# A change to a kernel

A Trainium2 kernel in raw Bass. Each change is traced through the code before it is run; then its result is given, and at the end why.

## The inputs

From the reference program:

~~~python
D_MODEL = 1024
BATCH = 1
SEQ = 512
DEPTH = 1
ROPE_THETA = 500000.0
EPS = 1e-6
Q_BLOCK = 128
A_HEADS = 8
A_KV_HEADS = 2
A_HEAD_DIM = 64
A_ROT_DIM = A_HEAD_DIM // 4
IDX_HEADS = 8
IDX_DIM = 64
IDX_ROT_DIM = IDX_DIM // 4
INDEX_TOPK_MAX = 256
B_HEADS = 8
B_Q_RANK = 256
B_KV_RANK = 128
B_NOPE_DIM = 64
B_ROPE_DIM = 32
B_V_DIM = 64
D_FF = 2816
CONV_WIDTH = 3
A_Q_W = A_HEADS * A_HEAD_DIM
A_KV_W = A_KV_HEADS * A_HEAD_DIM
IDX_Q_W = IDX_HEADS * IDX_DIM
B_OUT_W = B_HEADS * B_V_DIM
IN_SPLITS = [A_Q_W, A_KV_W, A_KV_W, IDX_Q_W, IDX_DIM, IDX_HEADS,
             B_Q_RANK, B_KV_RANK, B_ROPE_DIM, D_MODEL, D_MODEL]
IN_PROJ_W = int(sum(IN_SPLITS))
IN_OFFSETS = [int(o) for o in np.cumsum(IN_SPLITS)[:-1]]
N_META = 16
GRID_W = 64
HEAD_DIM = 64
BLOCK = 128
A_HEADS_2 = 4
NA_ROWS_MAX = 8
NA_COLS = 16
C_HEADS = 8
C_KV_HEADS = 2
WINDOW = 128
T5_BUCKETS = 32
T5_MAX_DIST = 128
N_BRANCH = 3
BRANCH_W = 512
A_COLS = 3 * A_HEADS_2 * 2 * HEAD_DIM
NEG = -1e30
def setup_inputs(seed=0):
    out = dict(first_inputs(seed))
    for name, value in second_inputs(seed + 1).items():
        if name != "x":
            out[name + "_2"] = value
    return out
def setup_inputs(seed=0):
    import zlib
    import numpy as np
    out = dict(_drawn_inputs(seed))
    spreads = {}
    factors = {'norm_mix_g': 3.638,
     'idx_k_norm_g': 4.987,
     'q_a_norm_g': 8.0,
     'kv_a_norm_g': 8.0,
     'norm_ffn_g': 3.201,
     'conv_b': 5.322,
     'lambda_q2_2': 4.402,
     'lambda_k2_2': 8.0,
     'subln_gain_2': 2.935,
     'sink_logits_2': 8.0,
     'norm_ffn2_2': 3.074}
    for name, (base, spread) in spreads.items():
        noise = np.random.default_rng([zlib.crc32(name.encode()), seed]).standard_normal(out[name].shape)
        drawn = base * np.exp(spread * noise) if base else spread * noise
        out[name] = __import__('jax').numpy.asarray(drawn.astype(out[name].dtype))
    for name, factor in factors.items():
        out[name] = (out[name] * factor).astype(out[name].dtype)
    return out
~~~

## The kernel

This version passes the check below. Parts that the changes do not touch are left out, as marked.

~~~python
from contextlib import ExitStack
import math
import numpy as np
import concourse.bass as bass
from concourse import mybir
P = 128
D = 1024
SEQ = 512
META = 16
T = META + SEQ
KT = D // P
D_FF = 2816
F_TILES = D_FF // P
HALF = F_TILES // 2
# ... lines 15 to 17 left out
NEG = -1e30
TAKEN = -3e38
LINE = 2 * T - 1
NEAR = T - 1
GRID_W = 64
# ... lines 23 to 25 left out
GRID = (2 * NA_ROWS - 1) * 127
# ... lines 27 to 42 left out
TILES = [(0, META)] + [(META + P * j, P) for j in range(SEQ // P)]
# ... lines 44 to 55 left out
    def turn(period, rot, rows, first=0):
# ... lines 57 to 84 left out
NORMS = {name: (KT, P, name not in ("norm_final_g", "final_norm_2"))
         for name in ("norm_mix_g", "norm_ffn_g", "norm_final_g", "norm_ffn1_2", "norm_mix_2", "norm_ffn2_2",
                      "final_norm_2")}
NORMS.update(idx_k_norm_g=(1, 64, False), q_a_norm_g=(2, P, True), kv_a_norm_g=(1, P, True))
# ... lines 89 to 98 left out
def norm_events(count, split, summed=False):
# ... lines 100 to 105 left out
BRANCHES = ("A2", "B2", "C2")
TURNS = [(name, i) for name in BRANCHES for i in range(4)]
def seen_tiles(t):
    return [k for k in range(1, 5) if abs(k - t) <= 1]
# ... lines 110 to 190 stand in the diff
def k_of_item(n):
# ... lines 192 to 202 stand in the diff
    return 4 * turn if turn <= 4 else 16 + 8 * (turn - 4)
def events(phase):
    kind = phase[0]
    if kind == "norm":
        count, _, split = NORMS[phase[1]]
        return 1, norm_events(count, split, phase[1] in SUMMED)
# ... lines 209 to 224 left out
    if kind == "mixers":
# ... lines 226 to 233 stand in the diff
        return 1, e
    if kind == "merge":
        e = {**items(1, 1), "table_in": 1}
# ... lines 237 to 241 left out
    if kind in ("proj_out", "down"):
# ... lines 243 to 252 left out
        self.engine, self.turn = engine, 0
    def enter(self, index):
        self.before, self.turn = {}, 0
# ... lines 256 to 259 left out
        self.turns, self.each = events(PHASES[index])
    def at(self, event, k):
        return self.turn * self.each.get(event, 0) + (self.before.get(event, 0) + k)
# ... lines 263 to 266 left out
        self.turn = 0
    def straight(self, turn, body):
        self.turn = turn
        body(turn)
        self.turn = 0
# ... lines 272 to 284 left out
def build(nc, A, out):
    with ExitStack() as ctx:
        def sb(name, shape, dt=F32):
            return ctx.enter_context(nc.sbuf_tensor(name, shape, dt))
# ... lines 289 to 296 left out
        raw = [sb(f"raw{s}", [P, HALF, P]) for s in range(2)]
        w_hi = [sb(f"w_hi{s}", [P, HALF, P], F32R) for s in range(2)]
        w_lo = [sb(f"w_lo{s}", [P, HALF, P], F32R) for s in range(2)]
        qbuf = sb("qbuf", [P, 2, T])
        kbuf = sb("kbuf", [P, 2, T])
        vT = sb("vT", [P, T])
        v_tok = sb("v_tok", [P, 5, P])
        probs = sb("probs", [P, 2, T])
# ... lines 305 to 311 stand in the diff
        const = sb("const", [P, 3 * P + 2 + GRID_W])
        ones = sb("ones", [P, P])
        gains = sb("gains", [P, 64])
# ... lines 315 to 321 stand in the diff
        cq_hi, cq_lo = hid_hi[:, 4:6, :], hid_lo[:, 4:6, :]
        ckv_hi, ckv_lo = hid_hi[:, 6:7, :], hid_lo[:, 6:7, :]
# ... lines 324 to 337 stand in the diff
        ping = [pt[:, b, 0:4, :].rearrange("p a b -> p (a b)") for b in range(2)]
        partner = flat(o_tok[:, :, :])[:, 0:SEQ]
# ... lines 340 to 355 left out
        lam_prod = kbuf[:, 1, 0:128].rearrange("p (a d) -> p a d", a=2)
        turns_f = pt[:, 0, 0:4, :].rearrange("p a b -> p (a b)")
# ... lines 358 to 370 stand in the diff
        near_dram = nc.dram_tensor("near_dram", (8, P, NEAR), F32)
        grids_dram = nc.dram_tensor("grids_dram", (8, GRID_W, GRID), F32)
        S = {name: ctx.enter_context(nc.semaphore(name)) for name in EVENTS}
# ... lines 374 to 392 left out
        branch = {"A1": by_rows(A["w_branch_a"]), "B1": by_rows(A["w_branch_b"])}
# ... lines 394 to 397 left out
        def segs(blk):
            return [(META, SEQ)] if blk == 1 else [(0, T // 2), (T // 2, T // 2)]
        def span(ap, blk):
            return ap[:, META:T] if blk == 1 else ap.rearrange("p (s n) -> p s n", s=2)
        def banks(ps, first, blk, rows=slice(0, P)):
            return ps[rows, first, 0:SEQ] if blk == 1 else ps[rows, first:first + 2, 0:T // 2]
# ... lines 404 to 419 left out
        def _(sp):
# ... lines 421 to 435 left out
            def spread(a, length):
                return bass.AP(a.tensor, 0, [[0, P], [1, length]])
# ... lines 438 to 448 left out
            def bias_load(b):
                u = 2 * b if b < 16 else b + 16
                name, i, t, hh = place_of_unit(u)
# ... lines 452 to 459 stand in the diff
                                      [[GRID - 1, GRID_W], [127, NA_ROWS], [1, GRID_W]])
                        sp.dma_start(dst[GRID_W * r:GRID_W * (r + 1), META:T].rearrange("p (y c) -> p y c", y=NA_ROWS),
                                     src).then_inc(landed, 16)
                else:
                    head, seen = 2 * i + hh, seen_tiles(t)
                    x = META + P * (3 + seen[0] - t)
                    sp.dma_start(dst[:, META:META + P * len(seen)],
                                 bass.AP(lines_dram, (head + 4) * (P * LINE) + (x + P - 1),
                                         [[LINE - 1, P], [1, P * len(seen)]])).then_inc(landed, 16)
                    sp.dma_start(dst[:, 0:META], bass.AP(near_dram, head * (P * NEAR) + (P * (4 - t) + P - 1),
                                                         [[NEAR - 1, P], [1, META]])).then_inc(landed, 16)
# ... lines 471 to 568 left out
        def _(pool):
# ... lines 570 to 577 left out
            for index, ph in enumerate(PHASES):
# ... lines 579 to 581 left out
                    def add(i, first=False):
                        for s in range(2):
                            pool.wait_ge(S["sq_ready"], n.at("sq_ready", s + 1))
                            pool.wait_ge(S["sq_added"], n.at("sq_added", s))
                            if first and s == 0:
                                ins = pool.tensor_copy(square_sum[:, c0:T], probs[:, s, c0:T])
                            else:
                                ins = pool.tensor_tensor(square_sum[:, c0:T], square_sum[:, c0:T], probs[:, s, c0:T],
                                                         ALU.add)
                            ins.then_inc(S["sq_added"], 1)
                    n.straight(0, lambda i: add(i, True))
                    n.loop(1, 4, add)
                if ph == ("mixers",):
                    mask = columns.rearrange("p (a c) -> p a c", a=1).to_broadcast([P, NA_ROWS, GRID_W])
                    sums = 0
                    for what, j, *part in ORDER:
                        if what == "pair" and 16 <= j + 2 < 32:
# ... lines 599 to 605 stand in the diff
                            sums += 1
                            pool.wait_ge(S["y_done"], n.at("y_done", KT + sums))
                            total = merged[:, ITEMS[j][2], META:T]
                            pool.tensor_tensor(total, total, gate_of[ITEMS[j][2]], ALU.add).then_inc(S["added"], 1)
        @block.tensor
        def _(pe):
            n = Tally(pe)
            def item(slot, k, tiles, m, xh, xl, blk, x_ready=None):
                pe.wait_ge(S[f"split{slot}"], n.at(f"split{slot}", k))
# ... lines 615 to 705 left out
            def mixers():
                def dense(j, first, end):
                    kind, name, at, tiles = ITEMS[j]
                    slot, k, wide = j % 2, k_of_item(j), kind in WIDE
                    if first == 0:
                        pe.wait_ge(S[f"split{slot}"], n.at(f"split{slot}", k))
                        pe.wait_ge(S[f"acc_free{slot}"], n.at(f"acc_free{slot}", k - 1))
# ... lines 713 to 720 stand in the diff
                            pe.wait_ge(S["xn_ready"], n.at("xn_ready", t + 1 - KT))
                        for w, x in ((w_hi, xh), (w_hi, xl), (w_lo, xh)):
                            for b, (c, size) in enumerate(segs(2 if wide else 1)):
                                mm = pe.matmul(acc[:, b if wide else slot, 0:size], w[slot][:, t, :], x[:, t, c:c + size],
                                               start=(t == 0 and w is w_hi and x is xh),
# ... lines 726 to 733 stand in the diff
                        for kind in ("kv" if name == "C2" else "k", "q"):
# ... lines 735 to 756 stand in the diff
                    if name == "A2":
# ... lines 758 to 776 stand in the diff
                    name, i = TURNS[turn]
# ... lines 778 to 795 stand in the diff
                        dense(j, *part)
                    elif what == "pair":
# ... lines 798 to 904 left out
        def _(act):
# ... lines 906 to 942 left out
                def exps(u):
                    b = u % 2
                    act.wait_ge(S["negm"], n.at("negm", u + 1))
                    if u >= 2:
                        act.wait_ge(S["rinv"], n.at("rinv", u - 1))
                    act.activation(probs[:, b, META:T], probs[:, b, META:T], ACT.Exp, bias=negm[:, b:b + 1],
                                   accum_out=rowsum[:, b:b + 1]).then_inc(S["probs"], 1)
# ... lines 950 to 998 left out
            def mixers(following):
                def take_item(j):
# ... lines 1001 to 1011 left out
                    elif kind == "kv":
# ... lines 1013 to 1015 left out
                        act.activation(span(vT[0:64, :], 2), banks(acc, 0, 2, slice(64, P)), ACT.Copy).then_inc(free, 1)
                    elif kind == "gate":
                        if name == "B2":
                            act.wait_ge(S["y_done"], n.at("y_done", at + 1))
                        elif name == "C2":
                            act.wait_ge(S["added"], n.at("added", at + 1))
                        act.activation(gate_of[at], acc[:, slot, :], ACT.Tanh, scale=0.5).then_inc(free, 1)
                    if j + 2 < len(ITEMS):
                        split_hi(slot, k + 1, ITEMS[j + 2][3])
                    else:
                        split_hi(slot, k + 1, following[slot])
                def exps(u):
# ... lines 1028 to 1040 stand in the diff
                    x, seen = TURNED["turn", v], columns_seen(name, t) // P
                    act.wait_ge(S["pt_full"], n.at("pt_full", x + 1))
# ... lines 1043 to 1080 stand in the diff
                        take_values(j)
                    elif what == "oturn":
                        take_outputs(j)
            for index, ph in enumerate(PHASES):
                n.enter(index)
                kind = ph[0]
                own, following = item_tiles(ph), more_tiles(index)
# ... lines 1088 to 1217 left out
        def _(dve):
# ... lines 1219 to 1291 left out
                    dve.tensor_scalar(negm[:, b:b + 1], mx[:, b:b + 1], -1.0, None, ALU.mult).then_inc(S["negm"], 1)
# ... lines 1293 to 1336 left out
            def mixers(following):
# ... lines 1338 to 1352 left out
                def score(u):
                    name, i, t, hh = place_of_unit(u)
                    b, load = u % 4, load_of_unit(u)
                    cols = slice(0, columns_seen(name, t))
                    if name == "B2":
                        dve.wait_ge(S["bias_ok"], n.at("bias_ok", u - 31))
                    else:
                        dve.wait_ge(S[f"bias_in{load % RING}"], n.at(f"bias_in{load % RING}", bias_landed(load)))
                    dve.wait_ge(S["s_full"], n.at("s_full", u // 2 + 1))
                    if u >= 4:
                        turned = TURNED["turn", (u - 4) // 2 if u - 4 < 32 else u - 20]
                        dve.wait_ge(S["pt_full"], n.at("pt_full", turned + 1))
# ... lines 1365 to 1425 stand in the diff
                    x, g = TURNED["oturn", turn], GAIN["subln_gain_2"]
                    if name == "A2":
                        dve.wait_ge(S["o_root"], n.at("o_root", i + 1))
# ... lines 1429 to 1454 stand in the diff
                        take_low(j)
            for index, ph in enumerate(PHASES):
                n.enter(index)
                kind = ph[0]
                own, following = item_tiles(ph), more_tiles(index)
                if kind == "setup":
# ... lines 1461 to 1467 left out
                    for b in range(3):
                        size = min(352, LINE - 352 * b)
# ... lines 1470 to 1636 left out
    arrays.update(c_square=square, c_onehot=onehot, c_band=band)
# ... lines 1638 to 1643 left out
~~~

## The check

Each version is built for the chip and then run in the instruction-level simulator with its race detector on. The run must end, and the outputs must be finite and agree with the reference within bounds. A version can fail by a data race, a semaphore race, a deadlock, NaN or inf, wrong values, a read of memory that it has not written, or a refusal by the build. The simulator fills memory that was never written with NaN and refuses most reads of bytes that still belong to an earlier tile.

## Change 1, to the kernel above

~~~diff
--- before.py
+++ after.py
@@ -110,81 +110,105 @@
 def columns_seen(name, t):
     return META + P * len(seen_tiles(t)) if name == "C2" else T
 def work_of_mixers():
-    items, order, slots = [], [], []
+    items, order = [], []
     def add(kind, name, index):
         items.append((kind, name, index, 4 if kind == "branch" else KT))
         return len(items) - 1
-    def whole(n):
-        order.append(("dense", n, 0, items[n][3]))
-    def spread(numbers, places):
+    def dense(n, first, end):
+        order.append(("dense", n, first, end))
+    def share(numbers, places):
         tiles = [(n, k) for n in numbers for k in range(items[n][3])]
         at, out = 0, []
         for j in range(places):
             end, mine = (j + 1) * len(tiles) // places, []
-            for n, k in tiles[at:end]:
+            while at < end:
+                n, k = tiles[at]
+                if mine and mine[-1][1] != n and j + 1 < places and {items[n][0], items[mine[-1][1]][0]} & set(WIDE):
+                    break
                 if mine and mine[-1][1] == n:
                     mine[-1] = ("dense", n, mine[-1][2], k + 1)
                 else:
                     mine.append(("dense", n, k, k + 1))
+                at += 1
             out.append(mine)
-            at = end
         return out
-    whole(add("k", "A2", 0))
-    whole(add("q", "A2", 0))
+    def values_of_turn(turn):
+        return range(4 * turn, 4 * turn + 4) if turn < 4 else range(8 * turn - 16, 8 * turn - 8)
+    def events_of(turn, name):
+        mine = values_of_turn(turn)
+        for v in mine:
+            more = None
+            if v + 1 < VALUES:
+                yield ("turn", v + 1)
+                yield None
+                q = (unit_of_value(v + 1)) // 2
+                if (v + 1 < 16 or v % 2 == 0) and q + 2 < PAIRS:
+                    more = ("pair", q + 2)
+            if more:
+                yield more
+                yield None
+            if v == mine[-1] and turn + 1 < len(TURNS):
+                following, j = TURNS[turn + 1]
+                if following != "C2" or j % 2 == 0:
+                    yield ("vturn", turn + 1)
+                    yield None
+            yield ("value", v)
+            yield None
+            if v == mine[0] and turn:
+                yield ("oturn", turn - 1)
+                yield None
+    n = [add(kind, "A2", 0) for kind in "kqv"]
+    dense(n[0], 0, KT)
+    dense(n[1], 0, KT)
     order.append(("pair", 0))
-    whole(add("v", "A2", 0))
-    order.append(("vturn", 0))
+    dense(n[2], 0, KT // 2)
+    order.append(("pair", 1))
+    dense(n[2], KT // 2, KT)
+    order.extend([("vturn", 0), ("turn", 0)])
+    started = False
     for turn, (name, i) in enumerate(TURNS):
         numbers = []
         if turn + 1 < len(TURNS):
             following, j = TURNS[turn + 1]
-            if following != "C2":
-                numbers += [add(kind, following, j) for kind in "kqv"]
-            else:
+            if following == "C2":
                 numbers += [add("kv", following, j)] if j % 2 == 0 else []
                 numbers.append(add("q", following, j))
+            else:
+                numbers += [add(kind, following, j) for kind in ("kqv" if turn == 0 else "qv")]
         before = BRANCHES[BRANCHES.index(name) - 1] if name != "A2" else None
         for m in (2 * i, 2 * i + 1):
             if before:
                 numbers.append(add("branch", before, m))
             numbers.append(add("gate", name, m))
-        last = turn + 1 == len(TURNS)
-        late = numbers.pop() if last else None
-        each = 3 if name == "A2" else 5
-        chunks = iter(spread(numbers, 4 * each + (1 if turn else 0) + (0 if last else 1)))
-        for t in range(4):
-            pair = 4 * turn + t
-            if pair + 1 < 4 * len(TURNS):
-                order.append(("pair", pair + 1))
-            order += next(chunks)
-            if t == 0 and turn:
-                order.append(("oturn", turn - 1))
-                order += next(chunks)
-            for v in ([pair] if name == "A2" else [2 * pair - 16, 2 * pair - 15]):
-                order.append(("turn", v))
-                order += next(chunks)
-                order.append(("value", v))
-                order += next(chunks)
-        if not last:
-            following, j = TURNS[turn + 1]
-            if following != "C2" or j % 2 == 0:
-                order.append(("vturn", turn + 1))
-            order += next(chunks)
-        else:
-            order.append(("oturn", turn))
-            whole(late)
-            for m in range(KT):
-                whole(add("branch", "C2", m))
+        if turn + 2 < 8:
+            numbers.append(add("k", *TURNS[turn + 2]))
+        sequence = ([] if started else [None, ("pair", 2)]) + list(events_of(turn, name))
+        started = True
+        chunks = iter(share(numbers, sequence.count(None)))
+        for e in sequence:
+            if e is None:
+                order.extend(next(chunks))
+            else:
+                order.append(e)
+    order.append(("oturn", len(TURNS) - 1))
+    for m in range(KT):
+        n = add("branch", "C2", m)
+        dense(n, 0, items[n][3])
     return items, order
-ITEMS, ORDER = work_of_mixers()
 PAIRS, VALUES = 48, 80
 UNITS = 2 * PAIRS
+WIDE = ("k", "v", "kv")
+def unit_of_value(v):
+    return 2 * v if v < 16 else v + 16
+ITEMS, ORDER = work_of_mixers()
 TURNED = {e: x for x, e in enumerate(e for e in ORDER if e[0] in ("turn", "vturn", "oturn"))}
-WIDE = ("k", "v", "kv")
+META_TURNED = {e: x for x, e in enumerate(e for e in ORDER if e[0] == "vturn" or
+                                          e[0] == "turn" and (e[1] < 16 or e[1] % 2 == 0))}
+TURN_LIST = list(TURNED)
+def meta_event(v):
+    return META_TURNED["turn", v if v < 16 else v // 2 * 2]
 def keys_at(name, i):
     return i // 2 if name == "C2" else i % 2
-def unit_of_value(v):
-    return 2 * v if v < 16 else v + 16
 def place_of_unit(u):
     name, i = TURNS[u // 8]
     return name, i, u // 2 % 4 + 1, u % 2
@@ -192,11 +216,15 @@
     return n // 2 + 1
 def pair_of_load(b):
     return b if b < 16 else (b + 16) // 2
-RING = 4
+RING, SLOT = 4, T + META
 def bias_landed(b):
-    return 16 * sum(1 if x < 16 else 2 for x in range(b % RING, b + 1, RING))
+    return 32 * (b // RING + 1)
 def load_of_unit(u):
     return u // 2 if u < 32 else u - 16
+def real_first(u):
+    return u < 64 and u % 2 == 0
+def places_in(u):
+    return (0, SEQ) if real_first(u) else (META, 0)
 def inverses(u):
     return u // 2 + 1 if u < 32 else u - 15
 def outputs_before(turn):
@@ -226,8 +254,9 @@
         e = items(len(ITEMS[0::2]), len(ITEMS[1::2]))
         count = {name: sum(x[0] == name for x in ORDER) for name in ("pair", "turn", "value", "vturn", "oturn")}
         gates, branches = (sum(x[0] == kind for x in ITEMS) for kind in ("gate", "branch"))
-        e.update(s_full=count["pair"], scored=UNITS, negm=UNITS, probs=UNITS, lam_step=16, mixed=32,
-                 pt_full=len(TURNED), pt_a=len(TURNED), pt_b=len(TURNED), o_full=VALUES, rinv=16 + 64, o_out=VALUES,
+        e.update(s_full=count["pair"], meta_scored=32, scored=UNITS, negm=UNITS, probs=UNITS, lam_step=16, mixed=32,
+                 pt_full=len(TURNED), pt_a=len(TURNED), meta_full=len(META_TURNED),
+                 meta_out=len(META_TURNED), o_low=len(TURNS), o_full=VALUES, rinv=16 + 64, o_out=VALUES,
                  sink_exp=32, sink_sum=32, squares_in=4, o_root=4, o_rstd=4, o_scaled=4, gate_ready=gates,
                  y_done=branches, added=16, bias_ok=32)
         e.update({f"bias_in{r}": bias_landed(max(b for b in range(80) if b % RING == r)) for r in range(RING)})
@@ -305,7 +334,7 @@
         pt = sb("pt", [P, 2, 5, P])
         o_tok = sb("o_tok", [P, 5, P])
         bias = sb("bias", [P, 2, 5, T])
-        aux = sb("aux", [P, 6 * SEQ + 32])
+        aux = sb("aux", [P, 7 * SEQ + 32])
         cos_a, sin_a = aux[:, 0:SEQ], aux[:, SEQ:2 * SEQ]
         cos_b, sin_b = aux[0:96, 2 * SEQ:3 * SEQ], aux[0:96, 3 * SEQ:4 * SEQ]
         index_sum = aux[:, 4 * SEQ:6 * SEQ].rearrange("p (j n) -> p j n", j=2)
@@ -315,7 +344,7 @@
         conv = sb("conv", [P, 4, 2 * F_TILES])
         small = sb("small", [P, 72])
         index_w = sb("index_w", [P, 4, 8])
-        stats = sb("stats", [P, 32])
+        stats = sb("stats", [P, 44])
         eye, turn_a, turn_b = const[:, 0:P], const[:, P:2 * P], const[0:96, 2 * P:2 * P + 96]
         freq_a, freq_b = const[:, 3 * P:3 * P + 1], const[0:96, 3 * P + 1:3 * P + 2]
         columns = const[:, 3 * P + 2:3 * P + 2 + GRID_W]
@@ -324,14 +353,18 @@
         o_hi, o_lo = hid_hi[:, 0:4, :], hid_lo[:, 0:4, :]
         outputs = {"A2": (hid_hi[:, 0:4, :], hid_lo[:, 0:4, :]), "B2": (hid_hi[:, 4:8, :], hid_lo[:, 4:8, :]),
                    "C2": (hid_hi[:, 0:4, :], hid_lo[:, 0:4, :])}
-        gate_of = ([bias[:, (RING + m) // 5, (RING + m) % 5, META:T] for m in range(6)] +
+        ring = bias[:, :, :, :].rearrange("p a b c -> p (a b c)")
+        bias_ring = [ring[:, r * SLOT:(r + 1) * SLOT] for r in range(RING)]
+        gate_of = ([ring[:, RING * SLOT + m * SEQ:RING * SLOT + (m + 1) * SEQ] for m in range(6)] +
                    [aux[:, 0:SEQ], aux[:, SEQ:2 * SEQ]])
         probs_2 = aux[:, 2 * SEQ:2 * SEQ + 2 * T].rearrange("p (b n) -> p b n", b=2)
         prob_of = [probs[:, 0, :], probs[:, 1, :], probs_2[:, 0, :], probs_2[:, 1, :]]
-        o_rows = aux[:, 2 * SEQ + 2 * T:3 * SEQ + 2 * T].rearrange("p (t d) -> p t d", t=4)
-        o_square = aux[:, 3 * SEQ + 2 * T:4 * SEQ + 2 * T].rearrange("p (t d) -> p t d", t=4)
+        o_rows_of = [aux[:, (2 + b) * SEQ + 2 * T:(3 + b) * SEQ + 2 * T].rearrange("p (t d) -> p t d", t=4) for b in range(2)]
+        o_square = aux[:, 4 * SEQ + 2 * T:5 * SEQ + 2 * T].rearrange("p (t d) -> p t d", t=4)
         values_of = [v_tok, o_tok]
-        bias_ring = [bias[:, r // 5, r % 5, :] for r in range(RING)]
+        meta_pairs = [pt[0:META, :, 0, :], raw[0][0:META, KT:KT + 2, :]]
+        def meta_of(v):
+            return meta_pairs[v // 2 % 2][:, v % 2, :]
         tmp = [pt[:, b, :, :].rearrange("p a b -> p (a b)")[:, 0:T] for b in range(2)]
         square_sum = vT[:, :]
         root, rstd = vT[:, :], flat(v_tok[:, :, :])[:, 0:T]
@@ -358,13 +391,17 @@
         mx, negm, rowsum, rinv = small[:, 0:2], small[:, 2:4], small[:, 4:6], small[:, 6:8]
         neg_lam, lam = small[:, 10:11], small[:, 12:16]
         sinks, max8 = small[:, 16:24], small[:, 26:34]
-        mx4, negm4, rowsum4, rinv4 = stats[:, 0:4], stats[:, 4:8], stats[:, 8:12], stats[:, 12:16]
-        sink_exp4, o_squares, o_root, o_rstd = stats[:, 16:20], stats[:, 20:24], stats[:, 24:28], stats[:, 28:32]
+        mx4, negm4, rowsum8, rinv8 = stats[:, 0:4], stats[:, 4:8], stats[:, 8:16], stats[:, 16:24]
+        sink_exp8, o_squares, o_root, o_rstd = stats[:, 24:32], stats[:, 32:36], stats[:, 36:40], stats[:, 40:44]
         eps = small[:, 34:35]
         posq_i, posq = small[:, 36:40].bitcast(I32), small[:, 40:44]
         table = small[0:32, 48:60]
         acc = ctx.enter_context(nc.psum_tensor("acc", [P, 4, 512], F32))
         sco = ctx.enter_context(nc.psum_tensor("sco", [P, 4, 512], F32))
+        turned_of = [acc[:, 2, :], sco[:, 3, :]]
+        meta_turned = sco[0:META, 1, 32:32 + 2 * P]
+        score_of = [sco[:, 0:2, :].rearrange("p a b -> p (a b)")[:, 0:T],
+                    sco[:, 1:3, :].rearrange("p a b -> p (a b)")[:, SEQ - META:2 * SEQ]]
         line_dram = nc.dram_tensor("line_dram", (2, 12, LINE), F32)
         rpb_dram = nc.dram_tensor("rpb_dram", (8, 15, 127), F32)
         lines_dram = nc.dram_tensor("lines_dram", (12, P, LINE), F32)
@@ -452,8 +489,9 @@
                 dst, landed = bias_ring[b % RING], S[f"bias_in{b % RING}"]
                 sp.wait_ge(S["scored"], n.at("scored", 2 * pair_of_load(b - RING) + 2 if b >= RING else 0))
                 if name == "A2":
-                    sp.dma_start(dst, bass.AP(lines_dram, i * (P * LINE) + (P * (4 - t) + P - 1), [[LINE - 1, P], [1, T]])
-                                 ).then_inc(landed, 16)
+                    for to, keys in ((0, T), (T, META)):
+                        sp.dma_start(dst[:, to:to + keys], bass.AP(lines_dram, i * (P * LINE) + (P * (4 - t) + P - 1),
+                                                                   [[LINE - 1, P], [1, keys]])).then_inc(landed, 16)
                 elif name == "B2":
                     for r in range(2):
                         src = bass.AP(grids_dram, (2 * i + hh) * (GRID_W * GRID) + ((9 - 2 * t - r) * 127 + GRID_W - 1),
@@ -599,7 +637,8 @@
                             for u in (2 * j + 4, 2 * j + 5):
                                 b = load_of_unit(u)
                                 pool.wait_ge(S[f"bias_in{b % RING}"], n.at(f"bias_in{b % RING}", bias_landed(b)))
-                                pool.memset(bias_ring[b % RING][:, 0:META], 0.0)
+                                zero = T if real_first(u) else 0
+                                pool.memset(bias_ring[b % RING][:, zero:zero + META], 0.0)
                                 grid = bias_ring[b % RING][:, META:T].rearrange("p (y c) -> p y c", y=NA_ROWS)
                                 pool.tensor_tensor(grid, grid, mask, ALU.add).then_inc(S["bias_ok"], 1)
                         elif what == "dense" and ITEMS[j][0] == "branch" and part[1] == 4 and ITEMS[j][1] != "A2":
@@ -713,8 +752,7 @@
                         if wide or j > 0 and ITEMS[j - 1][0] in WIDE:
                             pe.wait_ge(S[f"acc_free{1 - slot}"], n.at(f"acc_free{1 - slot}", (j + 1) // 2))
                         if kind == "branch":
-                            split = TURNED["oturn", 4 * BRANCHES.index(name) + 3] + 1
-                            pe.wait_ge(S["pt_b"], n.at("pt_b", split))
+                            pe.wait_ge(S["o_low"], n.at("o_low", 4 * BRANCHES.index(name) + 4))
                     xh, xl = outputs[name] if kind == "branch" else (xn_hi, xn_lo)
                     for t in range(first, end):
                         if j == 0:
@@ -726,8 +764,12 @@
                                                stop=(t == tiles - 1 and w is w_lo))
                     if end == tiles:
                         mm.then_inc(S[f"item_done{slot}"], 1)
+                counts = dict(pairs=0, meta=0)
                 def scores(pair):
                     name, i, t, _ = place_of_unit(2 * pair)
+                    counts["pairs"] += 1
+                    if name != "C2":
+                        pe.wait_ge(S["meta_out"], n.at("meta_out", counts["meta"]))
                     if pair == 0:
                         pe.wait_ge(S["root_ready"], n.at("root_ready", 0))
                     if t == 1:
@@ -735,22 +777,36 @@
                             j = ITEMS.index((kind, name, i // 2 * 2 if kind == "kv" else i, KT))
                             pe.wait_ge(S[f"acc_free{j % 2}"], n.at(f"acc_free{j % 2}", k_of_item(j)))
                     pe.wait_ge(S["scored"], n.at("scored", 2 * pair))
-                    parts = [(b, 0, c, size) for b, (c, size) in enumerate(segs(2))]
                     if name == "C2":
                         seen = seen_tiles(t)
                         size = P * len(seen)
-                        parts = ([(0, 0, 0, META + size)] if seen[0] == 1 else
-                                 [(0, META, TILES[seen[0]][0], size), (0, 0, 0, META)])
-                    for b, to, c, size in parts:
-                        for hh in range(2):
-                            r = slice(64 * hh, 64 * hh + 64)
-                            mm = pe.matmul(sco[:, 2 * hh + b, to:to + size], qbuf[r, i % 2, TILES[t][0]:TILES[t][0] + P],
-                                           kbuf[r, keys_at(name, i), c:c + size], start=True, stop=True)
+                        parts = ([(0, 0, META + size)] if seen[0] == 1 else
+                                 [(META, TILES[seen[0]][0], size), (0, 0, META)])
+                        parts = [(hh, 2 * hh, to, c, keys) for to, c, keys in parts for hh in range(2)]
+                    else:
+                        parts = [(0, 1, 0, 0, META), (0, 0, 0, META, SEQ), (1, 2, 0, META, SEQ), (1, 1, SEQ - META, 0, META)]
+                    for x, (hh, bank, to, c, size) in enumerate(parts):
+                        r = slice(64 * hh, 64 * hh + 64)
+                        if name != "C2" and x == 3:
+                            pe.wait_ge(S["meta_scored"], n.at("meta_scored", pair + 1))
+                        mm = pe.matmul(sco[:, bank, to:to + size], qbuf[r, i % 2, TILES[t][0]:TILES[t][0] + P],
+                                       kbuf[r, keys_at(name, i), c:c + size], start=True, stop=True)
+                        if name != "C2" and x == 0:
+                            mm.then_inc(S["meta_scored"], 1)
                     mm.then_inc(S["s_full"], 1)
-                def bank_free(x, v):
-                    pe.wait_ge(S["pt_a"], n.at("pt_a", x))
-                    pe.wait_ge(S["pt_b"], n.at("pt_b", x))
-                    pe.wait_ge(S["o_out"], n.at("o_out", v))
+                def bank_free(x):
+                    if x >= 2:
+                        pe.wait_ge(S["pt_a"], n.at("pt_a", x - 1))
+                        kind, turn = TURN_LIST[x - 2]
+                        if kind == "oturn":
+                            pe.wait_ge(S["o_low"], n.at("o_low", turn + 1))
+                def turn_meta(sources):
+                    pe.wait_ge(S["scored"], n.at("scored", 2 * counts["pairs"]))
+                    pe.wait_ge(S["meta_out"], n.at("meta_out", counts["meta"]))
+                    counts["meta"] += 1
+                    for k, (src, side) in enumerate(sources):
+                        mm = pe.transpose(meta_turned[:, k * P:k * P + side], src, eye[0:side, 0:side])
+                    mm.then_inc(S["meta_full"], 1)
                 def turn_probs(v):
                     u = unit_of_value(v)
                     name, i, t, hh = place_of_unit(u)
@@ -758,19 +814,30 @@
                         pe.wait_ge(S["mixed"], n.at("mixed", 2 * v + 2))
                     else:
                         pe.wait_ge(S["probs"], n.at("probs", u + 1))
-                    bank_free(TURNED["turn", v], v)
+                    if ("turn", v) in META_TURNED:
+                        if name != "A2":
+                            pe.wait_ge(S["probs"], n.at("probs", u + 2))
+                        turn_meta([(prob_of[w % 4][:, places_in(w)[1]:places_in(w)[1] + META], P)
+                                           for w in ([u] if name == "A2" else [u, u + 1])])
+                    x, (real, _) = TURNED["turn", v], places_in(u)
+                    bank_free(x)
                     for b in range(columns_seen(name, t) // P):
-                        pe.transpose(acc[:, 2, b * P:(b + 1) * P], prob_of[u % 4][:, META + b * P:META + (b + 1) * P], eye)
-                    pe.transpose(acc[0:META, 3, 0:P], prob_of[u % 4][:, 0:META], eye).then_inc(S["pt_full"], 1)
+                        mm = pe.transpose(turned_of[x % 2][:, b * P:(b + 1) * P],
+                                          prob_of[u % 4][:, real + b * P:real + (b + 1) * P], eye)
+                    mm.then_inc(S["pt_full"], 1)
                 def values(v):
                     name, i, t, hh = place_of_unit(unit_of_value(v))
                     ready = TURNED["turn", v] + 1
                     pe.wait_ge(S["pt_a"], n.at("pt_a", ready))
-                    pe.wait_ge(S["pt_b"], n.at("pt_b", ready))
+                    pe.wait_ge(S["meta_out"], n.at("meta_out", meta_event(v) + 1))
+                    if v >= 1:
+                        pe.wait_ge(S["o_out"], n.at("o_out", v))
+                    o = v % 2 * P
                     d = slice(0, P) if name == "A2" else slice(64 * hh, 64 * hh + 64) if name == "B2" else slice(0, 64)
                     seen = [(k, 1 + b, P) for b, k in enumerate(seen_tiles(t) if name == "C2" else range(1, 5))]
                     for k, place, size in [*seen, (0, 0, META)]:
-                        mm = pe.matmul(acc[:, 3, P:P + d.stop - d.start], pt[0:size, v % 2, place, :],
+                        keys = meta_of(v) if place == 0 else pt[:, v % 2, place, :]
+                        mm = pe.matmul(acc[:, 3, o:o + d.stop - d.start], keys,
                                        values_of[keys_at(name, i)][0:size, k, d], start=place == 1, stop=place == 0)
                     mm.then_inc(S["o_full"], 1)
                 def turn_values(turn):
@@ -778,18 +845,22 @@
                     kind, d = ("kv", 64) if name == "C2" else ("v", P)
                     j = ITEMS.index((kind, name, i, KT))
                     pe.wait_ge(S[f"acc_free{j % 2}"], n.at(f"acc_free{j % 2}", k_of_item(j)))
-                    bank_free(TURNED["vturn", turn], outputs_before(turn))
-                    for t in (1, 2, 3, 4, 0):
+                    x = TURNED["vturn", turn]
+                    turn_meta([(vT[0:d, 0:META], d)])
+                    bank_free(x)
+                    for t in range(1, 5):
                         c, size = TILES[t]
-                        dst = acc[0:size, 3, 0:d] if t == 0 else acc[:, 2, (t - 1) * P:(t - 1) * P + d]
-                        mm = pe.transpose(dst, vT[0:d, c:c + size], eye[0:d, 0:d])
+                        mm = pe.transpose(turned_of[x % 2][:, (t - 1) * P:(t - 1) * P + d], vT[0:d, c:c + size],
+                                          eye[0:d, 0:d])
                     mm.then_inc(S["pt_full"], 1)
                 def turn_outputs(turn):
                     if turn < 4:
                         pe.wait_ge(S["o_scaled"], n.at("o_scaled", turn + 1))
-                    bank_free(TURNED["oturn", turn], outputs_before(turn + 1))
+                    pe.wait_ge(S["o_out"], n.at("o_out", outputs_before(turn + 1)))
+                    x = TURNED["oturn", turn]
+                    bank_free(x)
                     for t in range(4):
-                        mm = pe.transpose(acc[:, 2, t * P:(t + 1) * P], o_rows[:, t, :], eye)
+                        mm = pe.transpose(turned_of[x % 2][:, t * P:(t + 1) * P], o_rows_of[turn % 2][:, t, :], eye)
                     mm.then_inc(S["pt_full"], 1)
                 for what, j, *part in ORDER:
                     if what == "dense":
@@ -1028,13 +1099,14 @@
                     name, i, t, hh = place_of_unit(u)
                     b, cols = u % 4, slice(0, columns_seen(name, t))
                     act.wait_ge(S["negm"], n.at("negm", u + 1))
-                    if u >= 4:
-                        act.wait_ge(S["rinv"], n.at("rinv", inverses(u - 4)))
+                    r = u % 8
+                    if u >= 8:
+                        act.wait_ge(S["rinv"], n.at("rinv", inverses(u - 8)))
                     act.activation(prob_of[b][:, cols], prob_of[b][:, cols], ACT.Exp, bias=negm4[:, b:b + 1],
-                                   accum_out=rowsum4[:, b:b + 1]).then_inc(S["probs"], 1)
+                                   accum_out=rowsum8[:, r:r + 1]).then_inc(S["probs"], 1)
                     if name == "C2":
                         head = 2 * i + hh
-                        act.activation(sink_exp4[:, b:b + 1], sinks[:, head:head + 1], ACT.Exp,
+                        act.activation(sink_exp8[:, r:r + 1], sinks[:, head:head + 1], ACT.Exp,
                                        bias=negm4[:, b:b + 1]).then_inc(S["sink_exp"], 1)
                 def take_probs(v):
                     name, i, t, hh = place_of_unit(unit_of_value(v))
@@ -1043,38 +1115,46 @@
                     if v >= 2:
                         act.wait_ge(S["o_full"], n.at("o_full", v - 1))
                     act.activation(pt[:, v % 2, 1:1 + seen, :],
-                                   acc[:, 2, 0:P * seen].rearrange("p (j q) -> p j q", j=seen), ACT.Copy).then_inc(
-                        S["pt_a"], 1)
+                                   turned_of[x % 2][:, 0:P * seen].rearrange("p (j q) -> p j q", j=seen),
+                                   ACT.Copy).then_inc(S["pt_a"], 1)
                 def take_values(turn):
                     name, i = TURNS[turn]
                     d = 64 if name == "C2" else P
-                    act.wait_ge(S["pt_full"], n.at("pt_full", TURNED["vturn", turn] + 1))
+                    x = TURNED["vturn", turn]
+                    act.wait_ge(S["pt_full"], n.at("pt_full", x + 1))
                     act.activation(values_of[keys_at(name, i)][:, 1:5, 0:d],
-                                   acc[:, 2, :].rearrange("p (j q) -> p j q", j=4)[:, :, 0:d], ACT.Copy).then_inc(
+                                   turned_of[x % 2].rearrange("p (j q) -> p j q", j=4)[:, :, 0:d], ACT.Copy).then_inc(
                         S["pt_a"], 1)
                 def root_of_head(i):
                     act.wait_ge(S["o_out"], n.at("o_out", 4 * i + 4))
                     for t in range(4):
-                        last = act.activation(o_square[:, t, :], o_rows[:, t, :], ACT.Square, accum_out=o_squares[:, t:t + 1])
+                        last = act.activation(o_square[:, t, :], o_rows_of[i % 2][:, t, :], ACT.Square, accum_out=o_squares[:, t:t + 1])
                     last.then_inc(S["squares_in"], 1)
                     act.wait_ge(S["squares_in"], n.at("squares_in", i + 1))
                     act.activation(o_root, o_squares, ACT.Sqrt, scale=1.0 / P, bias=eps).then_inc(S["o_root"], 1)
                 def take_outputs(turn):
                     name, i = TURNS[turn]
-                    act.wait_ge(S["pt_full"], n.at("pt_full", TURNED["oturn", turn] + 1))
+                    x = TURNED["oturn", turn]
+                    act.wait_ge(S["pt_full"], n.at("pt_full", x + 1))
                     dst, g = outputs[name][0][:, i, META:T], GAIN["subln_gain_2"]
                     if name == "A2":
-                        act.activation(dst, acc[:, 2, :], ACT.Identity, scale=gains[:, g:g + 1]).then_inc(S["pt_a"], 1)
+                        act.activation(dst, turned_of[x % 2], ACT.Identity, scale=gains[:, g:g + 1]).then_inc(S["pt_a"], 1)
                     else:
-                        act.activation(dst, acc[:, 2, :], ACT.Copy).then_inc(S["pt_a"], 1)
+                        act.activation(dst, turned_of[x % 2], ACT.Copy).then_inc(S["pt_a"], 1)
+                asked, scored_by = 1, {0: 1}
                 for what, j, *part in ORDER:
                     if what == "dense" and part[1] == ITEMS[j][3]:
                         take_item(j)
-                    elif what == "pair":
+                    elif what == "pair" and j < 2:
                         exps(2 * j)
                         exps(2 * j + 1)
                     elif what == "turn":
                         take_probs(j)
+                        for u in range(scored_by[j] * 2 + 2, asked * 2 + 2):
+                            exps(u)
+                        scored_by[j + 1] = asked
+                    elif what == "pair":
+                        asked = j
                     elif what == "value" and j < 16 and j % 4 == 3:
                         root_of_head(j // 4)
                     elif what == "vturn":
@@ -1365,61 +1445,70 @@
                     dve.tensor_copy(small[0:1, 70:71], small[0:1, 34:35])
                     head = 2 * i + hh
                     least = sinks[:, head:head + 1] if name == "C2" else -3e38
+                    out, biases = prob_of[b][:, cols], bias_ring[load % RING]
                     if name == "C2":
-                        out, added, biases = prob_of[b][:, cols], sco[:, 2 * hh, cols], bias_ring[load % RING][:, cols]
+                        added, biases = sco[:, 2 * hh, cols], biases[:, cols]
                     else:
-                        out, added = span(prob_of[b], 2), banks(sco, 2 * hh, 2)
-                        biases = span(bias_ring[load % RING], 2)
+                        added, biases = score_of[hh], (biases[:, META:SLOT] if real_first(u) else biases[:, 0:T])
                     dve.tensor_tensor_reduce(out=out, in0=added, in1=biases, scale=0.125, scalar=least, op0=ALU.add,
                                              op1=ALU.max, accum_out=mx4[:, b:b + 1]).then_inc(S["scored"], 1)
                     dve.wait_ge(S["scored"], n.at("scored", u + 1))
                     dve.tensor_scalar(negm4[:, b:b + 1], mx4[:, b:b + 1], -1.0, None, ALU.mult).then_inc(S["negm"], 1)
                 def mix_maps(pair):
-                    b = 2 * pair % 4
+                    b, r = 2 * pair % 4, 2 * pair % 8
                     first, second = prob_of[b], prob_of[b + 1]
                     dve.wait_ge(S["probs"], n.at("probs", 2 * pair + 2))
-                    dve.reciprocal(rinv4[:, b:b + 2], rowsum4[:, b:b + 2]).then_inc(S["rinv"], 1)
+                    dve.reciprocal(rinv8[:, r:r + 2], rowsum8[:, r:r + 2]).then_inc(S["rinv"], 1)
                     dve.wait_ge(S["rinv"], n.at("rinv", pair + 1))
-                    dve.tensor_scalar(rinv4[:, b + 1:b + 2], rinv4[:, b + 1:b + 2], neg_lam, None, ALU.mult).then_inc(
+                    dve.tensor_scalar(rinv8[:, r + 1:r + 2], rinv8[:, r + 1:r + 2], neg_lam, None, ALU.mult).then_inc(
                         S["lam_step"], 1)
-                    dve.tensor_scalar(first, first, rinv4[:, b:b + 1], None, ALU.mult).then_inc(S["mixed"], 1)
+                    dve.tensor_scalar(first, first, rinv8[:, r:r + 1], None, ALU.mult).then_inc(S["mixed"], 1)
                     dve.wait_ge(S["lam_step"], n.at("lam_step", pair + 1))
                     dve.wait_ge(S["mixed"], n.at("mixed", 2 * pair + 1))
-                    dve.scalar_tensor_tensor(out=first, in0=second, scalar=rinv4[:, b + 1:b + 2], in1=first, op0=ALU.mult,
-                                             op1=ALU.add).then_inc(S["mixed"], 1)
+                    for to, size, at in ((0, SEQ, META), (SEQ, META, 0)):
+                        last = dve.scalar_tensor_tensor(out=first[:, to:to + size], in0=second[:, at:at + size],
+                                                        scalar=rinv8[:, r + 1:r + 2], in1=first[:, to:to + size],
+                                                        op0=ALU.mult, op1=ALU.add)
+                    last.then_inc(S["mixed"], 1)
                 def take_meta(v):
-                    x = TURNED["turn", v]
-                    dve.wait_ge(S["pt_full"], n.at("pt_full", x + 1))
-                    if v >= 2:
-                        dve.wait_ge(S["o_full"], n.at("o_full", v - 1))
-                    dve.tensor_copy(pt[0:META, v % 2, 0, :], acc[0:META, 3, 0:P]).then_inc(S["pt_b"], 1)
+                    x = META_TURNED["turn", v]
+                    dve.wait_ge(S["meta_full"], n.at("meta_full", x + 1))
+                    last = v + 1 if v >= 16 else v
+                    if last >= 4:
+                        dve.wait_ge(S["o_full"], n.at("o_full", last - 3))
+                    if v < 16:
+                        dve.tensor_copy(meta_of(v), meta_turned[:, 0:P]).then_inc(S["meta_out"], 1)
+                    else:
+                        dve.tensor_copy(meta_pairs[v // 2 % 2], meta_turned.rearrange("p (a b) -> p a b", a=2)).then_inc(
+                            S["meta_out"], 1)
                 def take_output(v):
                     u = unit_of_value(v)
                     name, i, t, hh = place_of_unit(u)
-                    b, turn = u % 4, u // 8
-                    if turn > 0 and t == 1:
-                        dve.wait_ge(S["pt_full"], n.at("pt_full", TURNED["oturn", turn - 1] + 1))
+                    b, turn, o = u % 8, u // 8, v % 2 * P
+                    if turn > 1 and t == 1:
+                        dve.wait_ge(S["pt_full"], n.at("pt_full", TURNED["oturn", turn - 2] + 1))
                     if name == "A2":
                         dve.wait_ge(S["o_full"], n.at("o_full", v + 1))
-                        dve.tensor_copy(o_rows[:, t - 1, :], acc[:, 3, P:2 * P]).then_inc(S["o_out"], 1)
+                        dve.tensor_copy(o_rows_of[turn % 2][:, t - 1, :], acc[:, 3, o:o + P]).then_inc(S["o_out"], 1)
                         return
                     dve.wait_ge(S["probs"], n.at("probs", u + 1))
                     if name == "C2":
                         dve.wait_ge(S["sink_exp"], n.at("sink_exp", u - 63))
-                        dve.tensor_tensor(rowsum4[:, b:b + 1], rowsum4[:, b:b + 1], sink_exp4[:, b:b + 1],
+                        dve.tensor_tensor(rowsum8[:, b:b + 1], rowsum8[:, b:b + 1], sink_exp8[:, b:b + 1],
                                           ALU.add).then_inc(S["sink_sum"], 1)
                         dve.wait_ge(S["sink_sum"], n.at("sink_sum", u - 63))
-                    dve.reciprocal(rinv4[:, b:b + 1], rowsum4[:, b:b + 1]).then_inc(S["rinv"], 1)
+                    dve.reciprocal(rinv8[:, b:b + 1], rowsum8[:, b:b + 1]).then_inc(S["rinv"], 1)
                     dve.wait_ge(S["rinv"], n.at("rinv", inverses(u)))
                     dve.wait_ge(S["o_full"], n.at("o_full", v + 1))
-                    dve.tensor_scalar(o_rows[:, t - 1, 64 * hh:64 * hh + 64], acc[:, 3, P:P + 64], rinv4[:, b:b + 1], None,
+                    dve.tensor_scalar(o_rows_of[turn % 2][:, t - 1, 64 * hh:64 * hh + 64], acc[:, 3, o:o + 64], rinv8[:, b:b + 1], None,
                                       ALU.mult).then_inc(S["o_out"], 1)
                 def take_meta_values(turn):
                     name, i = TURNS[turn]
                     d = 64 if name == "C2" else P
-                    dve.wait_ge(S["pt_full"], n.at("pt_full", TURNED["vturn", turn] + 1))
-                    dve.tensor_copy(values_of[keys_at(name, i)][0:META, 0, 0:d], acc[0:META, 3, 0:d]).then_inc(
-                        S["pt_b"], 1)
+                    x = META_TURNED["vturn", turn]
+                    dve.wait_ge(S["meta_full"], n.at("meta_full", x + 1))
+                    dve.tensor_copy(values_of[keys_at(name, i)][0:META, 0, 0:d], meta_turned[:, 0:d]).then_inc(
+                        S["meta_out"], 1)
                 def take_low(turn):
                     name, i = TURNS[turn]
                     hi, lo = (x[:, i, META:T] for x in outputs[name])
@@ -1429,26 +1518,31 @@
                         dve.reciprocal(o_rstd, o_root).then_inc(S["o_rstd"], 1)
                         dve.wait_ge(S["o_rstd"], n.at("o_rstd", i + 1))
                         for t in range(4):
-                            last = dve.tensor_scalar(o_rows[:, t, :], o_rows[:, t, :], o_rstd[:, t:t + 1], None, ALU.mult)
+                            last = dve.tensor_scalar(o_rows_of[turn % 2][:, t, :], o_rows_of[turn % 2][:, t, :], o_rstd[:, t:t + 1], None, ALU.mult)
                         last.then_inc(S["o_scaled"], 1)
                     dve.wait_ge(S["pt_a"], n.at("pt_a", x + 1))
                     if name == "A2":
-                        dve.scalar_tensor_tensor(out=lo, in0=acc[:, 2, :], scalar=gains[:, g:g + 1], in1=hi.bitcast(F32),
-                                                 op0=ALU.mult, op1=ALU.subtract).then_inc(S["pt_b"], 1)
+                        dve.scalar_tensor_tensor(out=lo, in0=turned_of[x % 2], scalar=gains[:, g:g + 1], in1=hi.bitcast(F32),
+                                                 op0=ALU.mult, op1=ALU.subtract).then_inc(S["o_low"], 1)
                     else:
-                        dve.tensor_tensor(lo, acc[:, 2, :], hi.bitcast(F32), ALU.subtract).then_inc(S["pt_b"], 1)
+                        dve.tensor_tensor(lo, turned_of[x % 2], hi.bitcast(F32), ALU.subtract).then_inc(S["o_low"], 1)
                 for what, j, *part in ORDER:
                     if what == "dense" and part[1] == ITEMS[j][3]:
                         take_item(j)
                     elif what == "pair":
                         score(2 * j)
                         score(2 * j + 1)
-                        if 1 <= j <= 16:
-                            mix_maps(j - 1)
+                        if j == 1:
+                            mix_maps(0)
                     elif what == "turn":
-                        take_meta(j)
+                        if ("turn", j) in META_TURNED:
+                            take_meta(j)
+                        if j == 0:
+                            mix_maps(1)
                     elif what == "value":
                         take_output(j)
+                        if j + 2 < 16:
+                            mix_maps(j + 2)
                     elif what == "vturn":
                         take_meta_values(j)
                     elif what == "oturn":
~~~

### Trace

1. Hunks, in order.
   - `work_of_mixers`: new `share` and `events_of`. Pairs run two ahead, turns one ahead, and a `k` item is made two turns ahead. `META_TURNED`, `TURN_LIST` and `meta_event` are new.
   - Bias ring: `SLOT` = 544, `bias_landed` = 32 per use, `real_first`/`places_in` give the layout.
   - Events: `meta_scored`, `meta_full`, `meta_out`, `o_low` added; `pt_b` gone from mixers.
   - Buffers: `aux` 7*SEQ+32, `stats` 44, two `o_rows_of`, `meta_pairs` (partly in `raw[0]`), `rowsum8`/`rinv8`/`sink_exp8`.
   - PSUM: `turned_of` = acc bank 2 and sco bank 3; `meta_turned` in sco bank 1; `score_of` spans banks 0-1 and 1-2.
   - SP and Pool: second A2 bias DMA, moved memset.
   - PE, ACT, DVE: new banks, waits and order.

2. Sizes. `bias` has 2·5·528 = 5280 columns; the ring takes 2176 and six gates 3072, in all 5248. In `aux`, `probs_2` is 1024..2080, `o_rows_of` 2080..2592 and 2592..3104, `o_square` 3104..3616 = 7·512+32. `stats` ends at 44. Growth is 2096 bytes per partition; the SBUF total cannot be formed.

3. Score layout. Even units before 64: keys go to bank 0, meta to bank 1 at 0:16, so the 528-wide view reads real first. Odd units: `sco[:,1:3]` from 496 gives bank 1 496:512, then bank 2. Bias `[:, META:SLOT]` is real at 16..528, then meta at 528..544. The A2 DMA fills `(T, META)`; the B2 memset uses `zero = T`. Odd units read 0:T. These agree, and `mix_maps` maps `(0, SEQ, META), (SEQ, META, 0)` correctly. C2 keeps meta first in banks 0 and 2.

4. Does any bias load give other than 32? A2 now issues two DMAs, B2 two rows, C2 two. Each wait takes the full 32(b//4+1), so partial DMA counts do not mislead. The next load waits on `scored` of the previous user. Closed.

5. Bank 1 has three users. Scores part x=0 runs from rows 0-63 and x=3 from rows 64-127; the Trainium skill's PSUM page says different row tiles must not write one bank at once. `pe.wait_ge(S["meta_scored"], ... pair + 1)` separates them, 32 increments for 32 pairs. `turn_meta` waits `scored` for `2 * counts["pairs"]`, so DVE has finished both score reads. The next non-C2 scores wait `meta_out`, and so does the next `turn_meta`. C2 scores leave bank 1 alone. Start flags clear bits, not data, so 0:16 survives x=3.

6. `turned_of`: event x waits `pt_a` x-1, meaning events through x-2 were copied by ACT; for an oturn it also waits `o_low`. DVE reads the bank only after `pt_a` x+1. Every event increments `pt_a`, in ORDER. Bank 3 of acc: `values(v)` waits `o_out` v, so the DVE read of v-1 is over before the PE writes, although columns alternate. Closed.

7. Are projections ready for the pairs? Turn 0 has 48 tiles in 14 places. Pair 4 follows five chunks. With the wide break, chunks end at 3, 6, 8, 13, 16, so A2 k 1 and q 1 (16 tiles) are exactly complete. Turn 1: pair 8 follows five of 14 chunks of 40 tiles, 14 against q's 8; its k came in turn 0. Turn 4: pair 20 follows 12 of 22, 26 tiles. Turn 7: pair 32 follows 12 of 22 chunks of 40, about 21 against kv plus q = 16. The last place never breaks, so all tiles are placed.

8. Branch waits. `o_low` 4 is needed by branch A2 0, at tile 16 of turn 4; oturn 3 follows three chunks, 6 tiles. In turn 8, branch B2 0 is tile 8, and oturn 7 follows 3·32//21 = 4. C2 branches follow oturn 11. No cycle.

9. First trips of the new pipeline. Pairs 0 and 1 are exponentiated at their events; `mix_maps(0)` runs at pair 1. Turn 0 needs `mixed` 2. `mix_maps(1)` follows take_meta(0). Pair 2's exps run in ACT after take_probs(1), and `mix_maps(2)` follows output 0, before turn 2. Middle: turn 16 needs units 32 and 33; pair 16 precedes turn 15, where ACT exponentiates them. Last: pair 47 is at v=74, its exps at turn 76, its first turn 78. Values through 13 release A2 mixes through 15.

10. Probability slots: score(36) and score(37) wait turns 16 and 17, and pair 18 stands after turn 17. A2 pair v+3 waits turn v+1, already issued. `pt_full` is on a transpose after the meta transposes, and the Trainium skill's TensorE page says matmuls end in program order, so it covers them.

11. Does `negm4` get overwritten under the C2 sink exponent? Probs alone precede that read of an odd unit. Its exps stand at turn v-2, while turn v+1 waits through `bank_free` for `pt_a` of at least turn v-1, a later ACT instruction on a FIFO engine. The following score waits that turn. Closed.

12. Meta slots: four, by v//2%2 and v%2. A2 v=4 waits `o_full` 1; pair v=16,17 waits 14, through value 13, whose slot it replaces. `values` waits `meta_event(v)+1`. `raw[0]` tiles 8 and 9 lie beyond the KT=8 tiles an item of mixers loads. Both parts start at partition 0, and DVE copies PSUM to SBUF, which is legal.

13. Stat and output rings. `rowsum8` reuse waits `rinv` of u-8. `o_rows_of` reuse at turn>1 waits oturn turn-2; for A2 the squares precede `o_root`, hence that oturn. vturn t+1 writes the other value slot; its transposes follow all values of turn t-1 on the PE.

14. Early k: kbuf slot 0 for A2 2 is at tiles 40..47 of turn 0, after pair 3. The guarding wait in `take_item` is left out. SP's ordering of item and bias loads is also left out, as is the definition of `EVENTS`; no printed line shows a fault there.

15. The riskiest access is the shared sco bank 1; `turn_meta`'s waits on `scored` and `meta_out`, with the scores wait on `meta_out`, close it. No printed line yields a race, cycle or wrong operand. The remaining doubt rests on the left-out waits of step 14. The forecast is a pass.

Verdict before the run: it passes the check (chance of passing: 75 in 100).

### Result

The version failed with a data race.

~~~text
RaceCondition: Single-core race (core 0)
READ(v_tok) without proper synchronization with prior op WRITE(v_tok) which is Activation instruction #1025, but this READ is only synchronized with Activation instructions through #1020.
Prior Instruction I-10707 : ACT Activation wait:S[pt_full]>=129 out=[dt.float32@v_tok_set+128:[[640, 128], [128, 4], [1, 64]]] in=[dt.float32@acc_set+1024:[[2048, 128], [128, 4], [1, 64]], 0, 1, 0] func=ActivationFunctionType.Copy  update:S[pt_a]++1
Current Instruction I-6960 :  PE Matmult wait:S[o_out]>=48 out=[dt.float32@acc_set+1536:[[2048, 128], [1, 64]]] in=[dt.float32@v_tok_set+128:[[640, 128], [1, 64]], dt.float32@pt_set+128:[[1280, 128], [1, 128]]] start_tensor_calc=True stop_tensor_calc=False tile_size=(128, 128) tile_position=(0, 0) 
~~~

## Trying a fix

The message pairs the ACT copy of a C2 value turn into `v_tok`, 64 columns wide, with a PE matmul that reads it. The matmul's wait, `o_out` at least 48, makes it `values(48)`, the first value of turn 8. `events_of` now issues turn 48, then `vturn` 8, then value 47, turn 49 and value 48. By ORDER, turn 48 is event 63 and `vturn` 8 is event 64. `values(48)` waits `pt_a` for 64 copies and `bank_free` of turn 49, event 65, also for 64; the copy needed is the 65th. Before the change each `vturn` stood ahead of its first turn, so `ready` covered it. The prefetched turn set this off. A repair must wait for the later of the two events. `vturn` 10 has the same order, and the `meta_event` wait has the same slip, covered only indirectly by `o_out`. The reader is the place that keeps the new order.

~~~diff
--- before.py
+++ after.py
@@ -828,7 +828,9 @@
                 def values(v):
                     name, i, t, hh = place_of_unit(unit_of_value(v))
-                    ready = TURNED["turn", v] + 1
+                    source = unit_of_value(v) // 8 - (i % 2 if name == "C2" else 0)
+                    ready = max(TURNED["turn", v], TURNED["vturn", source]) + 1
+                    meta_ready = max(meta_event(v), META_TURNED["vturn", source]) + 1
                     pe.wait_ge(S["pt_a"], n.at("pt_a", ready))
-                    pe.wait_ge(S["meta_out"], n.at("meta_out", meta_event(v) + 1))
+                    pe.wait_ge(S["meta_out"], n.at("meta_out", meta_ready))
                     if v >= 1:
                         pe.wait_ge(S["o_out"], n.at("o_out", v))
~~~

Each value now waits for the ACT and DVE copies of both its probabilities and its value tile. `source` maps odd C2 turns to the even turn that has a `vturn`, so every key exists. The vturn precedes the value in ORDER and its copies need no later PE work, so no cycle arises. Each semaphore has one incrementing engine in ORDER. No total or buffer changes. The remaining risk is a second fault in C2 or in the left-out guards of `take_item`. Chance of passing: 77 in 100.

The patched version passed the check.

The patched version passed the same check, so no second fault showed there; it was not run on a chip. The patch cures the fault: `values` waits for the very copy it reads. It gives up no overlap beyond that dependence and keeps the reordering whole. The `META_TURNED` term only makes explicit an order that `o_out` already gave, and no run tested it alone. The order is not special to `vturn` 8 and 10: in the changed `events_of`, `vturn` 1 to 7 also stand after the first `turn` of their turn, so the count in `ready` falls one short there too, though the message names only the read in turn 8. The patch covers these as well. Yielding the `vturn` ahead of the next turn's first `turn` in `events_of` was another place to mend; it was not run.

## Why change 1 failed

A cumulative wait covers only the increments up to its count. `values` has two producers on ACT, the probability copy and the value copy, and the count of the probability copy serves both only while the value copy is the earlier event. The kernel before the change kept that order, so the single `ready` on `pt_a` protected `v_tok` and `o_tok` alike. The Trainium skill's overview page calls engines independent and unsynchronized access to one memory a real hazard, so a chip could use stale values; no run shows how often.

The trace in hindsight. Step 13 checked only half of the value tiles: "vturn t+1 writes the other value slot; its transposes follow all values of turn t-1 on the PE." That settles the overwrite of old values. The read of the new values after ACT's copy was never tested. Step 12 likewise quoted `meta_event(v)+1` for the probability slots and stopped there, and step 6 proved bank reuse, not the consumer's wait.

The false step is 15: "No printed line yields a race, cycle or wrong operand" does not hold, because the printed `events_of` and `values` yield this race, and the remaining doubt did not rest only on left-out waits.

Walking the one boundary from value 47 to value 48 through `events_of`, and comparing each wait's count with the position of the `vturn`, would have found it. The chunk counts for turn 0 in step 7 hold.

To carry over. When a reordering moves one producer's event past another, recheck every wait that used the later event's count to cover both producers, testing the first read of each buffer as well as its reuse.
